# A change to a kernel

A Trainium2 kernel in raw Bass. Each change is traced through the code before it is run; then its result is given, and at the end why.

## The inputs

From the reference program:

~~~python
D_MODEL = 2048
BATCH = 1
SEQ = 256
DEPTH = 1
ATTN_WIDTH = D_MODEL // 2
SSM_WIDTH = D_MODEL - ATTN_WIDTH
HEAD_DIM = 128
N_HEADS = ATTN_WIDTH // HEAD_DIM
ROT_DIM = HEAD_DIM // 4
ROPE_THETA = 500000.0
DILATED_PATTERNS = ((128, 1), (512, 4), (2048, 16))
ATT_BLOCK = 128
SSM_GROUP = 16
N_SSM_GROUPS = SSM_WIDTH // SSM_GROUP
SSM_STATE = 64
DT_MIN = 1e-3
DT_MAX = 1e-1
D_FF = -(-8 * D_MODEL // (3 * 256)) * 256
IN_WIDTH = 3 * ATTN_WIDTH + SSM_WIDTH
RMS_EPS = 1e-6
N_MEM = 256
LRU_WIDTH = D_MODEL
LRU_BLOCKS = 16
LRU_BLOCK_DIM = LRU_WIDTH // LRU_BLOCKS
CONV_WIDTH = 4
LRU_C = 8.0
N_Q_HEADS = 16
N_KV_HEADS = 4
Q_GROUP = N_Q_HEADS // N_KV_HEADS
WINDOW = 128
BLOCK = 128
N_X_HEADS = 4
X_HEAD_DIM = D_MODEL // N_X_HEADS
D_FF_2 = 4 * D_MODEL
N_BRANCH = 3
ROPE_THETA_2 = 10000.0
EPS = 1e-6
SPLITS = (LRU_WIDTH, LRU_WIDTH, N_Q_HEADS * HEAD_DIM, N_KV_HEADS * HEAD_DIM,
          N_KV_HEADS * HEAD_DIM, N_X_HEADS * X_HEAD_DIM, N_BRANCH * D_MODEL)
def setup_inputs(seed=0):
    out = dict(first_inputs(seed))
    for name, value in second_inputs(seed + 1).items():
        if name != "x":
            out[name + "_2"] = value
    return out
def setup_inputs(seed=0):
    import zlib
    import numpy as np
    out = dict(_drawn_inputs(seed))
    spreads = {}
    factors = {'norm1_g': 5.095,
     'a_re': 200.0,
     'log_dt': 2.679,
     'b_re': 12.067,
     'b_im': 12.04,
     'c_re': 11.556,
     'c_im': 12.088,
     'b_glu': 8.0,
     'norm2_g': 2.972,
     'norm_mem_2': 6.925,
     'br_f_2': 200.0,
     'bi_f_2': 190.862,
     'br_b_2': 200.0,
     'bi_b_2': 193.295,
     'attn_sink_2': 176.576,
     'conv_b_2': 8.0,
     'wr_f_2': 4.773,
     'wi_f_2': 2.736,
     'wr_b_2': 4.746,
     'wi_b_2': 2.699,
     'a_im': 3.06,
     'w_br_attn_2': 3.225}
    for name, (base, spread) in spreads.items():
        noise = np.random.default_rng([zlib.crc32(name.encode()), seed]).standard_normal(out[name].shape)
        drawn = base * np.exp(spread * noise) if base else spread * noise
        out[name] = __import__('jax').numpy.asarray(drawn.astype(out[name].dtype))
    for name, factor in factors.items():
        out[name] = (out[name] * factor).astype(out[name].dtype)
    return out
~~~

## The kernel

This version passes the check below. Parts that the changes do not touch are left out, as marked.

~~~python
import math
from contextlib import ExitStack
import numpy as np
import concourse.bass as bass
from concourse import mybir
D = 2048
T = 256
P = 128
KT = D // P
AW = 1024
HD = 128
H1 = AW // HD
# ... lines 13 to 17 left out
GC = 256
UNITS = 4
SLOTS = 8
RING = 4
# ... lines 22 to 28 left out
VEC = {}
# ... lines 30 to 35 left out
class At:
    def __init__(self, reg, k, c):
        self.reg, self.k, self.c = reg, k, c
    def __call__(self, mul=1, add=0):
        c = mul * self.c + add
        if self.reg is None:
            return c
        e = self.reg if mul * self.k == 1 else self.reg * (mul * self.k)
        return e + c if c > 0 else e - (-c) if c < 0 else e
    def plus(self, n):
        return At(self.reg, self.k, self.c + n)
    def before(self):
        return self.plus(-1)
    def times(self, n):
        return At(self.reg, self.k * n, self.c * n)
    def halved(self):
        return At(self.reg, self.k // 2, self.c // 2)
# ... lines 53 to 61 left out
        self.kt = w.shape[3] // GC
        self.first = Gemm.bodies_before
# ... lines 64 to 77 left out
def program(nc, A, out):
# ... lines 79 to 81 left out
    in_u = Gemm(A["w_in_u"], 2, unroll=2)
# ... lines 83 to 103 left out
    with ctx:
        def sb(name, shape, dt=f32):
            return ctx.enter_context(nc.sbuf_tensor(name, shape, dt))
        def sem(name):
            return ctx.enter_context(nc.semaphore(name))
        RAW = sb("weights", [P, RING, UNITS * GC])
        HI = sb("weights_hi", [P, RING, UNITS * GC], f32r)
        LO = sb("weights_lo", [P, RING, UNITS * GC], f32r)
# ... lines 112 to 116 left out
        ZP = sb("projections", [P, 2 * KT, T])
# ... lines 118 to 125 left out
        rms = sb("rms", [P, 2, T])
# ... lines 127 to 129 left out
        consts = sb("consts", [P, 4])
# ... lines 131 to 133 left out
        row_cols = sb("row_cols", [P, 8])
# ... lines 135 to 194 left out
        GP = ctx.enter_context(nc.psum_tensor("gemm_psum", [P, 4, 512], f32))
        bank_a = ctx.enter_context(nc.psum_tensor("bank_a", [P, 2, T], f32))
        bank_s = ctx.enter_context(nc.psum_tensor("bank_s", [P, 2, T], f32))
        bank_b = ctx.enter_context(nc.psum_tensor("bank_b", [P, 2, T], f32))
        bank_y = ctx.enter_context(nc.psum_tensor("bank_y", [P, 2, T], f32))
        last_rows = [GP[:, 2 + n, :].rearrange("p (a t) -> p a t", a=2) for n in range(2)]
        sum_banks = [(bank_a, bank_s), (bank_b, bank_y), last_rows, (bank_a, bank_s)]
        raw_in = [sem(f"raw_in{n}") for n in range(RING)]
        evac = [sem(f"evac{n}") for n in range(2)]
# ... lines 204 to 210 left out
        stage_in, row_sq, in_root, ident_in = sem("stage_in"), sem("row_sq"), sem("in_root"), sem("ident_in")
        pool_link, dve_link, act_link = sem("pool_link"), sem("dve_link"), sem("act_link")
        hi_done, lo_done, mm_done = sem("hi_done"), sem("lo_done"), sem("mm_done")
        angle_in, theta_done, angle_done, bbar_done = sem("angle_in"), sem("theta_done"), sem("angle_done"), sem("bbar_done")
# ... lines 215 to 218 left out
        cyc_done, frac_done, abs_done, trig_done = sem("cyc_done"), sem("frac_done"), sem("abs_done"), sem("trig_done")
# ... lines 220 to 240 left out
        up_lo = sem("up_lo")
        half_done, scaled, silu_scaled = sem("half_done"), sem("scaled"), sem("silu_scaled")
        ones_set = sem("ones_set")
# ... lines 244 to 250 stand in the diff
        def parts_loaded(eng, q, i, landed):
            wait(eng, bu_done, q(4, i - 1))
            step = in_scratch[ix(q()), 32 * i:32 * i + 32]
            for p, segments in enumerate((slice(0, 3, 2), slice(1, 4, 2), slice(0, 4, 3))):
# ... lines 255 to 258 left out
        def _(sp):
# ... lines 260 to 267 left out
            for g in stages:
                if g is mem_k:
                    sp.wait_ge(late_out, 32)
                for b, _ in g.stretches(sp, peel=g in (in_u, in_qk, out_attn)):
                    for j in range(SLOTS):
                        if g is in_u and b() == 0 and j < 4:
                            sp.dma_start(H[:, 4 * j:4 * j + 4, :], A["x"][:, 4 * j:4 * j + 4, :]).then_inc(x_in[j], 16)
                        wait(sp, lo_done, b(SLOTS, SLOTS * g.first + j - RING + 1))
                        sp.dma_start(RAW[:, j % RING:j % RING + 1, 0:g.kt * GC],
                                     g.w[ix(b(2, j // UNITS)), j % UNITS].rearrange("a p n -> p a n"))\
                          .then_inc(raw_in[j % RING], 16)
# ... lines 279 to 286 left out
            for n in range(8):
                sp.wait_ge(x_final, n + 1)
                cols = slice(512 * (n % 4), 512 * (n % 4) + 512)
                sp.dma_start(out[:, n // 4, cols], h_rows[:, n // 4, cols]).then_inc(stored, 16)
            sp.wait_ge(stored, 16 * 8)
        @block.tensor
        def _(pe):
            def first_of(b):
                return isinstance(b(), int) and b() == 0
            def rows(g, b, j, operands, squared=False, rows_before=False):
                bank = 2 * (b.c % 2)
# ... lines 298 to 305 left out
                xh, xl, off = operands
                pieces, at = [], j * g.kt * GC
                while at < (j + 1) * g.kt * GC:
                    size = min(512 - at % 512, (j + 1) * g.kt * GC - at)
# ... lines 310 to 323 stand in the diff
                wait(pe, lo_done, b(SLOTS, SLOTS * g.first + j + 1))
                if j % UNITS == 0 and rows_before:
                    pe.wait_ge(evac[0], g.first - 1 + p)
                    pe.wait_ge(evac[1], g.first - 1 + p)
                elif j % UNITS == 0:
                    wait(pe, evac[p], b(1, g.first))
                xh, xl, off = operands
                for n in range(2):
                    for k in range(g.kt):
                        kk = off + (j % UNITS) * g.kt + k
                        first, end = j % UNITS == 0 and k == 0, j % UNITS == UNITS - 1 and k == g.kt - 1
                        o = GP[:, 2 * p + n, 0:T]
                        if tokens_out:
                            cols = slice(k * GC, (k + 1) * GC)
                            wh, wl = HI[:, j % RING, cols], LO[:, j % RING, cols]
                            ah, al = xh[:, kk, n * P:(n + 1) * P], xl[:, kk, n * P:(n + 1) * P]
                            pe.matmul(o, ah, wh, start=first, stop=False)
                            pe.matmul(o, al, wh, start=False, stop=False)
                            mm = pe.matmul(o, ah, wl, start=False, stop=end)
                        else:
                            cols = slice(k * GC + n * P, k * GC + (n + 1) * P)
                            wh, wl = HI[:, j % RING, cols], LO[:, j % RING, cols]
                            pe.matmul(o, wh, xh[:, kk, :], start=first, stop=False)
                            pe.matmul(o, wh, xl[:, kk, :], start=False, stop=False)
                            mm = pe.matmul(o, wl, xh[:, kk, :], start=False, stop=end)
                mm.then_inc(mm_done, 1)
            def unit_pairs(g, b, j, rows_before):
                p = j // UNITS
                wait(pe, lo_done, b(SLOTS, SLOTS * g.first + j + 1))
                if j % UNITS == 0 and rows_before:
                    pe.wait_ge(evac[0], g.first - 1 + p)
# ... lines 355 to 367 stand in the diff
                wait(pe, pq_done, q(4, i))
                if i < 2 and isinstance(q(), int) and q() == 0:
                    pe.wait_ge(first_parts[i], 48)
                else:
                    wait(pe, parts_in[i % 2], q(96, 48 * (i // 2)))
                for n in range(2):
                    mm = pe.matmul(bank_b[:, n, :], in_parts[:, i % 2, n * P:(n + 1) * P], in_parts[:, i % 2, T:2 * T],
                                   start=True, stop=True)
                mm.then_inc(bu_done, 1)
            def ssm_out(q, i):
# ... lines 378 to 382 left out
                pe.matmul(o, c_stage[:, 0, 32 * i:32 * i + 32], state_h[:, 0, :], start=True, stop=False)
                pe.matmul(o, c_stage[:, 1, 32 * i:32 * i + 32], state_h[:, 1, :], start=False, stop=True)\
# ... lines 385 to 391 stand in the diff
                        ssm_out(q, 1)
                    elif not (isinstance(q(), int) and q() == 0):
# ... lines 394 to 398 left out
            def attention(slot, h):
# ... lines 400 to 404 left out
                if slot == 4:
                    wait(pe, rope_done, h(1, 1))
                    wait(pe, pt_copied, h())
                    for n in range(2):
                        mm = pe.matmul(bank_s[:, n, :], qk_rot[:, 0, n * P:(n + 1) * P], qk_rot[:, 1, :],
                                       start=True, stop=True)
                    mm.then_inc(scores_done, 1)
            def turned(h):
                wait(pe, probs_done, h(1, 1))
                for kt in range(2):
                    for n in range(2):
                        mm = pe.transpose(bank_s[:, kt, n * P:(n + 1) * P], probs[:, n, kt * P:(kt + 1) * P],
                                          ident[:, :])
                mm.then_inc(pt_done, 1)
            def pv(h):
                wait(pe, vs_done, h(1, 1))
                wait(pe, ol_done, h())
                for kt in range(2):
                    mm = pe.matmul(bank_a[:, 0, :], v_stage[:, kt, :], probs_t[:, kt, :], start=kt == 0, stop=kt == 1)
                mm.then_inc(pv_done, 1)
            def rows_spread(n):
                pe.wait_ge(row_diag, n + 1)
                pe.matmul(bank_a[:, 0, :], ones[:, :], rms[:, 1, :], start=True, stop=True).then_inc(row_spread, 1)
# ... lines 428 to 433 stand in the diff
                        mm = pe.transpose(bank[:, q % 2, n * P:(n + 1) * P], b_bar[n][:, 4 * q:4 * q + 4, :], ident[:, :])
                mm.then_inc(bt_done, 1)
            def residual_turned(c, before, source):
# ... lines 437 to 443 left out
                for t in range(4):
                    bank = ((bank_a, bank_s), (bank_b, bank_y))[c % 2][t // 2]
                    for n in range(2):
                        mm = pe.transpose(bank[:, t % 2, n * P:(n + 1) * P], source[:, n, (4 * c + t) * P:(4 * c + t + 1) * P],
                                          ident[:, :])
                mm.then_inc(res_turned, 1)
# ... lines 450 to 452 left out
            x, u = (XH, XL, 0), (UH, UL, 0)
            for b, _ in in_u.stretches(pe, peel=True):
# ... lines 455 to 461 stand in the diff
                        input_weights_turned()
                    units(in_u, b, j, x)
# ... lines 464 to 533 left out
            def lru(slot, b, before):
                if slot == 3:
                    c = b.plus(before)
                    for n in range(2):
# ... lines 538 to 540 left out
                        for m in range(4):
                            mm = pe.matmul(banks[m // 2][:, m % 2, :], lru_weights[n][:, m, :], lru_xc[n],
                                           start=True, stop=True)
                        mm.then_inc(lru_mm, 1)
# ... lines 545 to 554 left out
            pe.wait_ge(row_copied, 2)
# ... lines 556 to 600 left out
            def memory(slot, b):
# ... lines 602 to 610 left out
                if slot == 3 and half == 1:
# ... lines 612 to 616 left out
                    mm.then_inc(pt_done, 1)
                if slot == 5 and half == 1:
                    wait(pe, pt_copied, h(1, HEADS + 1))
                    for d in range(4):
                        bank = (bank_b, bank_y)[d // 2]
                        for kt in range(2):
                            mm = pe.matmul(bank[:, d % 2, :], mv[:, 2 * (d // 2) + kt, (d % 2) * P:(d % 2 + 1) * P],
                                           m_probs_t[:, kt, :], start=kt == 0, stop=kt == 1)
                    mm.then_inc(pv_done, 1)
            def merged_turn(c):
# ... lines 627 to 629 left out
                for t in range(4):
                    bank = ((bank_a, bank_s), (bank_b, bank_y))[c % 2][t // 2]
                    for n in range(2):
                        mm = pe.transpose(bank[:, t % 2, n * P:(n + 1) * P], merged[:, n, (4 * c + t) * P:(4 * c + t + 1) * P],
                                          ident[:, :])
                mm.then_inc(merged_turned, 1)
# ... lines 636 to 658 left out
            def sum_turned(c):
# ... lines 660 to 662 left out
                for t in range(4):
                    bank = sum_banks[c][t // 2]
                    for n in range(2):
                        mm = pe.transpose(bank[:, t % 2, n * P:(n + 1) * P],
                                          h_rows[:, n, (4 * c + t) * P:(4 * c + t + 1) * P], ident[:, :])
                mm.then_inc(z_turned, 1)
            for n, (up, down) in enumerate(ffn2):
                for b, _ in up.stretches(pe, peel=True):
                    for j in range(SLOTS):
                        if n == 0 and first_of(b):
# ... lines 673 to 681 left out
                            if j == 7:
                                pe.wait_ge(row_diag, 5)
                                pe.wait_ge(pre_lo, 4)
                                pe.matmul(bank_a[:, 0, :], ones[:, :], rms[:, 1, :], start=True, stop=True).then_inc(row_spread, 1)
# ... lines 686 to 710 left out
        def _(act):
# ... lines 712 to 715 left out
                act.wait_ge(act_link, links[0])
            def upper(g, b, j):
                wait(act, raw_in[j % RING], b(32, 32 * g.first + 16 * (j // RING) + 16))
# ... lines 719 to 731 stand in the diff
                pass
            act.wait_ge(vecs_in, 16)
            act.activation(small[:, 0, :], vec("log_dt"), ACT.Exp).then_inc(angle_in, 1)
            def upper_and_x(g, b, j):
                if b() == 0 and j < 4:
                    act.wait_ge(x_in[j], 16)
                    for k in range(4 * j, 4 * j + 4):
                        ins = act.activation(XH[:, k, :], H[:, k, :], ACT.Copy, scale=vec("norm1", k, 1))
# ... lines 740 to 750 left out
            def rows_staged(name, staged):
                for t in range(2):
                    act.dma_start(staged[:, t, :], A[name][:, t, :]).then_inc(stage_in, 16)
            def angles():
# ... lines 755 to 757 left out
                act.activation(small[:, 8, :], small[:, 6, :], ACT.Sin, scale=TWO_PI)
                act.activation(small[:, 9, :], small[:, 7, :], ACT.Sin, scale=-TWO_PI, bias=consts[:, 1:2])\
                   .then_inc(angle_done, 1)
            def tables_started():
                act.dma_start(steps[:, :], A["steps"]).then_inc(tabs_in, 16)
                act.dma_start(cos_sin[:, :, :], A["cos_sin"]).then_inc(tabs_in, 16)
                act.dma_start(masks[:, 0, :], A["masks1"]).then_inc(tabs_in, 16)
# ... lines 765 to 774 stand in the diff
                if slot == 3 and b() == 1:
                    act.wait_ge(bt_done, 1)
                    for n, bank in enumerate((bank_a, bank_s, bank_b, bank_y)):
                        ins = act.activation(UH[:, 2 * n:2 * n + 2, :], bank[:, :, :], ACT.Copy)
# ... lines 779 to 787 left out
            def input_upper(first):
                act.activation(UH[:, UT + first:UT + first + 4, :], ZP[:, first:first + 4, :], ACT.Copy).then_inc(uh_done, 1)
# ... lines 790 to 793 left out
            def tables(s, par):
# ... lines 795 to 798 left out
                act.activation(cos_t[par], acyc, ACT.Sin, scale=-TWO_PI, bias=consts[:, 1:2]).then_inc(trig_done, 1)
# ... lines 800 to 802 left out
            def attention(slot, h):
# ... lines 804 to 808 left out
                if slot == 6:
                    wait(act, nmax_done, h(1, 1))
                    for n in range(2):
                        ins = act.activation(probs[:, n, :], rot_tmp[:, n, :], ACT.Exp, scale=SCALE, bias=small[:, 20, n:n + 1],
                                             accum_out=small[:, 19, n:n + 1])
                    ins.then_inc(exp_done, 1)
                if slot == 7:
                    wait(act, rden_done, h(1, 1))
                    for n in range(2):
                        ins = act.activation(probs[:, n, :], probs[:, n, :], ACT.Copy, scale=small[:, 18, n:n + 1])
# ... lines 819 to 826 left out
            def qk_events(slot, b):
                ssm(slot, b, 0)
                if b() == 0 and slot == 0:
                    act.wait_ge(evac[1], in_u.first + 2)
                    input_upper(4)
                if b() == 0 and slot == 1:
                    input_out(3, 8, 4, UH, late_out, uh_done)
                if b() == 0 and slot == 2:
                    input_out(2, 8, 4, UL, late_out, ul_done)
# ... lines 836 to 842 stand in the diff
                if slot == 7:
                    act.wait_ge(parts_out, 64)
                    if b() == 2:
                        act.wait_ge(late_out, 32)
                    act.wait_ge(mem_in[b()], 16)
                    for k in range(4 * b(), 4 * b() + 4):
                        ins = act.activation(UH[:, k, :], mem_raw[b()][:, k % 4, :], ACT.Copy, scale=vec("mem", k, 1))
# ... lines 850 to 868 left out
            def gelu_part(start, stop):
                act.wait_ge(yt_done, stop)
                link(act.activation(ZP[:, start:stop, :], ZP[:, start:stop, :], ACT.Gelu_apprx_tanh))
                act.activation(XH[:, UT + start:UT + stop, :], ZP[:, start:stop, :], ACT.Copy).then_inc(yh_done, 1)
# ... lines 873 to 893 left out
            def glu_events(slot, b):
                if slot in (3, 7):
                    gidx = 2 * b() + slot // 4
                    act.wait_ge(mm_done, SLOTS * (glu.first + b()) + slot + 1)
                    for n in range(2):
                        ins = act.activation(ZP[:, UT + 2 * gidx + n, :], GP[:, 2 * (slot // 4) + n, 0:T], ACT.Sigmoid,
                                             bias=vec("b_glu", 2 * gidx + n, 1))
# ... lines 901 to 906 left out
            def residual_hi(c, before, gain):
                act.wait_ge(res_turned, before + c + 1)
                for t in range(4):
                    bank = ((bank_a, bank_s), (bank_b, bank_y))[c % 2][t // 2]
                    ins = act.activation(XH[:, 4 * c + t, :], bank[:, t % 2, :], ACT.Copy, scale=vec(gain, 4 * c + t, 1))
                ins.then_inc(res_hi, 1)
            def row_square(source, sums, n, b, count):
                act.wait_ge(h_sq, count)
                act.activation(acc[:, :, :].rearrange("p a t -> p (a t)"), source[:, n, 512 * b:512 * b + 512], ACT.Square,
                               accum_out=sums[:, n, b:b + 1]).then_inc(h_sq, 1)
# ... lines 917 to 928 left out
            def half_out(g, b, slot, dst):
                wait(act, mm_done, b(SLOTS, SLOTS * g.first + slot + 1))
                p = slot // 4
                act.activation(dst, GP[:, 2 * p:2 * p + 2, T:2 * T], ACT.Copy).then_inc(half_done, 1)
            def gated_upper(b, first):
                wait(act, act_gated, b(1, first + 1))
                act.activation(UH[:, ix(b(2), 2), :], ZP[:, 6:8, :], ACT.Copy).then_inc(act_hi, 1)
            def up_events(g, first):
                def f(slot, b):
                    if slot == 0 and first == 0 and isinstance(b(), int) and b() == 0:
                        act.wait_ge(h_summed, 1)
                        act.activation(row_cols[:, 2:4], row_cols[:, 0:2], ACT.Sqrt, scale=1.0 / D, bias=consts[:, 0:1]).then_inc(h_root, 1)
# ... lines 941 to 944 left out
                    if slot == 5:
                        wait(act, scaled, b(1, first + 1))
                        act.activation(ZP[:, 4:6, :], ZP[:, 2:4, :], ACT.Silu).then_inc(silu_done, 1)
# ... lines 948 to 964 left out
            def second_constants():
                act.wait_ge(turn_done, 1)
                link(act.activation(ang_tmp, ang, ACT.Abs))
                act.activation(cos_sin[0:64, 1, :], ang[0:64, :], ACT.Sin, scale=TWO_PI)
                act.activation(cos_sin[64:128, 1, :], ang[64:128, :], ACT.Sin, scale=-TWO_PI)
                act.activation(cos_sin[:, 0, :], ang_tmp, ACT.Sin, scale=-TWO_PI, bias=consts[:, 1:2])
            def lru_constants():
                link(act.activation(small[:, 0, :], vec("lam"), ACT.Abs))
                act.activation(small[:, 1, :], small[:, 0, :], ACT.Exp, scale=-1.0).then_inc(lam_exp, 1)
            done = 0
            for n, (up, down) in enumerate(ffn1):
# ... lines 976 to 981 left out
            def block_roots(slot):
                if slot == 0:
                    act.wait_ge(h_summed, 2)
# ... lines 985 to 991 stand in the diff
            def gelu_gate(b):
                wait(act, evac[0], b(1, lru_gate.first))
# ... lines 994 to 996 left out
            def lru(slot, b, before):
                c = b.plus(before)
                if slot == 3:
                    for n in range(2):
# ... lines 1001 to 1003 left out
                        for d in range(2):
                            act.activation(lru_a[n][:, d, :], banks[0][:, d, :], ACT.Sigmoid, bias=vec("br", c(2, 16 * d + n), 1))
                            ins = act.activation(lru_i[n][:, d, :], banks[1][:, d, :], ACT.Sigmoid, bias=vec("bi", c(2, 16 * d + n), 1))
# ... lines 1007 to 1019 left out
                if slot == 7:
                    for n in range(2):
                        wait(act, w_done, c(2, n + 1))
                        act.activation(lru_w[n], lru_w[n], ACT.Sqrt).then_inc(root_done, 1)
# ... lines 1024 to 1045 left out
            def local(slot, b):
                for n in range(2):
# ... lines 1048 to 1050 left out
                    if slot == 4 - 4 * n:
                        wait(act, nmax_done, h(1, H1 + 1))
                        for t in range(2):
                            act.activation(probs2[:, t, :], scores2[:, t, :], ACT.Exp, scale=SCALE, bias=small[:, 20, t:t + 1],
                                           accum_out=small[:, 19, t:t + 1])
                        act.activation(small[:, 19, 2:4], small[:, 20, 0:2], ACT.Exp, bias=vec("sink", h(), 1)).then_inc(exp_done, 1)
# ... lines 1057 to 1073 left out
            def memory(slot, b):
# ... lines 1075 to 1078 left out
                if slot == 0 and half == 1:
                    wait(act, nmax_done, h(1, HEADS + 1))
                    for t in range(2):
                        ins = act.activation(m_probs[:, t, :], m_probs[:, t, :], ACT.Exp, scale=M_SCALE, bias=small[:, 20, t:t + 1],
                                             accum_out=small[:, 19, t:t + 1])
# ... lines 1084 to 1091 left out
            def upper_chunk(src, hi, c):
                act.activation(hi[:, 4 * c:4 * c + 4, :], src[:, 4 * c:4 * c + 4, :], ACT.Copy).then_inc(op_hi, 1)
# ... lines 1094 to 1200 left out
        def _(dve):
# ... lines 1202 to 1206 left out
            def lower(g, b, j):
                wait(dve, hi_done, b(SLOTS, SLOTS * g.first + j + 1))
                cols = slice(0, g.kt * GC)
                dve.tensor_tensor(LO[:, j % RING, cols], RAW[:, j % RING, cols], HI[:, j % RING, cols].bitcast(f32),
                                  ALU.subtract).then_inc(lo_done, 1)
            def taken(g, b, slot):
                wait(dve, mm_done, b(SLOTS, SLOTS * g.first + slot + 1))
                return GP[:, 2 * (slot // 4):2 * (slot // 4) + 2, 0:T]
            def row(v):
                return v.unsqueeze(1).to_broadcast([P, 2, T])
            def row4(v):
                return v.unsqueeze(1).to_broadcast([P, 4, T])
# ... lines 1219 to 1265 left out
            def ssm_input_weights(first, stop):
                re, im = col(s_(13), 32), col(s_(14), 32)
                for n in range(first, stop):
                    if n == 0:
                        dve.wait_ge(b_in, 32)
                        tt(b_bar[0], b_raw[0], re, ALU.mult)
                    if n == 1:
                        tt(b_bar[1], b_raw[1], im, ALU.mult)
                    if n == 2:
                        tt(b_bar[0], b_bar[0], b_bar[1], ALU.subtract)
                    if n == 3:
                        tt(b_bar[1], b_raw[1], re, ALU.mult)
                    if n == 4:
                        tt(b_raw[0], b_raw[0], im, ALU.mult)
                    if n == 5:
                        dve.tensor_tensor(b_bar[1], b_bar[1], b_raw[0], ALU.add).then_inc(bbar_done, 1)
            def input_roots(n):
                dve.wait_ge(in_root, n + 1)
                dst = (rms_col[:, 0, :], row_cols[:, 6:8])[n]
                link(dve.reciprocal(dst, row_cols[:, 4 * n + 2:4 * n + 4]))
                dve.wait_ge(ident_in, 16)
                diagonal(dst).then_inc(row_diag, 1)
            def scaled_out(g, b, slot, dst):
                o = taken(g, b, slot)
                dve.tensor_tensor(dst, o, row(rms[:, 0, :]), ALU.mult).then_inc(evac[slot // 4], 1)
            def in_u_events(slot, b):
# ... lines 1292 to 1319 stand in the diff
                                  UH[:, UT + first:UT + first + 4, :].bitcast(f32), ALU.subtract).then_inc(ul_done, 1)
            def fractions(s):
                wait(dve, cyc_done, s(1, 1))
                dve.scalar_tensor_tensor(kcyc, kcyc, MAGIC, fcyc, ALU.subtract, ALU.subtract).then_inc(frac_done, 1)
            def rotate_in(s, par):
                wait(dve, bu_done, s(1, 1))
                wait(dve, trig_done, s(1, 1))
# ... lines 1327 to 1380 left out
                dve.tensor_tensor(XL[:, ix(h()), :], bank_a[:, 0:1, :], XH[:, ix(h()), :].bitcast(f32), ALU.subtract)\
                   .then_inc(ol_done, 1)
            def qk_events(slot, b):
# ... lines 1384 to 1390 stand in the diff
                    for k in range(4 * b(), 4 * b() + 4):
                        ins = dve.scalar_tensor_tensor(UL[:, k, :], mem_raw[b()][:, k % 4, :], vec("mem", k, 1),
                                                       UH[:, k, :].bitcast(f32), ALU.mult, ALU.subtract)
                    ins.then_inc(ml_done, 1)
                if slot in (3, 7):
                    scaled_out(in_qk, b, slot, ZP[:, ix(b(4, 8 + 2 * (slot // 4)), 2), :])
            def v_events(slot, b):
                ssm(slot, b, 2)
                if slot == 7:
                    wait(dve, mm_done, b(SLOTS, SLOTS * (in_v.first + 1)))
                    for n in range(2):
                        dve.tensor_scalar(values[:, n, 512 * b():512 * b() + 512], GP[:, 2 * b() + n, :], rms_col[:, 0, n:n + 1], None,
                                          ALU.mult).then_inc(evac[n], 1)
            def mem_out(g, slot, b, factor):
                p = slot // 4
                o = taken(g, b, slot)
# ... lines 1407 to 1430 left out
            def residual_summed(g, b):
                o, cols = body_taken(g, b)
                for n in range(2):
                    dve.tensor_tensor(h_rows[:, n, cols], h_rows[:, n, cols], o[:, n, :], ALU.add).then_inc(evac[n], 1)
            def residual_lower(c, before, gain):
                dve.wait_ge(res_hi, before + c + 1)
                for t in range(4):
                    k = 4 * c + t
                    bank = ((bank_a, bank_s), (bank_b, bank_y))[c % 2][t // 2]
# ... lines 1440 to 1446 left out
            def spread_copied(n):
                dve.wait_ge(row_spread, n + 1)
                link(dve.tensor_copy(rms[:, 0, :], bank_a[:, 0, :]))
# ... lines 1450 to 1478 left out
            def glu_events(slot, b):
                if slot == 7:
                    dve.wait_ge(evac[1], glu.first + b() + 1)
                    t, y = slice(UT + 4 * b(), UT + 4 * b() + 4), slice(4 * b(), 4 * b() + 4)
                    dve.tensor_tensor(ZP[:, t, :], ZP[:, t, :], ZP[:, y, :], ALU.mult).then_inc(gated, 1)
                    dve.wait_ge(gh_done, b() + 1)
                    dve.tensor_tensor(UL[:, y, :], ZP[:, t, :], UH[:, y, :].bitcast(f32), ALU.subtract).then_inc(gl_done, 1)
# ... lines 1486 to 1492 left out
            def second_norm(slot):
                if slot == 0:
                    dve.wait_ge(h_sq, 8)
                    dve.tensor_reduce(row_cols[:, 0:2], row_sums[:, :, :], AX.X, ALU.add).then_inc(h_summed, 1)
                if slot == 1:
                    dve.wait_ge(h_root, 1)
                    link(dve.reciprocal(row_cols[:, 2:4], row_cols[:, 2:4]))
                    diagonal(row_cols[:, 2:4]).then_inc(row_diag, 1)
            def halves_added(b, slot, halves, dst, half):
                p = slot // 4
                wait(dve, half_done, b(2, halves + p + 1))
                dve.tensor_tensor(dst, GP[:, 2 * p:2 * p + 2, 0:T], half, ALU.add).then_inc(evac[p], 1)
            def product(g, b, first):
                wait(dve, evac[1], b(1, g.first + 1))
                wait(dve, silu_scaled, b(1, first + 1))
                dve.tensor_tensor(ZP[:, 6:8, :], ZP[:, 6:8, :], ZP[:, 4:6, :], ALU.mult).then_inc(act_gated, 1)
# ... lines 1509 to 1512 left out
            def up_events(g, first):
                def f(slot, b):
# ... lines 1515 to 1523 left out
                    if slot == 4:
# ... lines 1525 to 1527 left out
                        dve.tensor_tensor(ZP[:, 2:4, :], ZP[:, 2:4, :], row(rms[:, 0, :]), ALU.mult).then_inc(scaled, 1)
                    if slot == 6:
                        wait(dve, silu_done, b(1, first + 1))
                        dve.tensor_tensor(ZP[:, 4:6, :], ZP[:, 4:6, :], row(rms[:, 0, :]), ALU.mult).then_inc(silu_scaled, 1)
# ... lines 1532 to 1544 left out
            def last_down_events(slot, b):
                if isinstance(b(), int) and b() == 0:
                    last_of_up(slot, ffn1[2][0], ffn1[0][0].bodies + ffn1[1][0].bodies)
                if slot == 7:
# ... lines 1549 to 1551 left out
                    cols = slice(512 * b(), 512 * b() + 512)
# ... lines 1553 to 1590 left out
            for n, (up, down) in enumerate(ffn1):
# ... lines 1592 to 1597 left out
            def block_norms(slot):
                if slot == 0:
                    dve.wait_ge(h_sq, 24)
                    dve.tensor_reduce(row_cols[:, 0:2], row_sums[:, :, :], AX.X, ALU.add)
                    link(dve.tensor_reduce(row_cols[:, 4:6], row_sums2[:, :, :], AX.X, ALU.add))
                    dve.memset(small[:, 23, 4:5], 0.0).then_inc(h_summed, 1)
                if slot == 1:
                    dve.wait_ge(h_root, 2)
                    link(dve.reciprocal(row_cols[:, 2:4], row_cols[:, 2:4]))
# ... lines 1607 to 1613 stand in the diff
                if slot == 3:
                    spread_copied(3)
                    dve.memset(small[:, 23, 5:6], 0.0).then_inc(row_copied, 2)
            def lru_in_events(slot, b):
                if isinstance(b(), int) and b() == 0:
                    block_norms(slot)
                if slot in (3, 7):
                    scaled_out(lru_in, b, slot, xr[:, ix(b(4, 2 * (slot // 4)), 2), :])
            def lru(slot, b, before):
                c = b.plus(before)
                if slot == 0:
                    for n in range(2):
                        src = xr[:, ix(c(2, n)), :].rearrange("p a t -> p (a t)")
# ... lines 1627 to 1630 left out
                        dve.tensor_scalar(v, src, tap(1), vec("conv_b", c(2, n), 1), ALU.mult, ALU.add).then_inc(conv_step, 1)
                        wait(dve, conv_step, c(6, 3 * n + 1))
                        dve.scalar_tensor_tensor(v[:, 1:T], src[:, 0:T - 1], tap(0), v[:, 1:T], ALU.mult, ALU.add).then_inc(conv_step, 1)
                        wait(dve, conv_step, c(6, 3 * n + 2))
                        dve.scalar_tensor_tensor(v[:, 0:T - 1], src[:, 1:T], tap(2), v[:, 0:T - 1], ALU.mult, ALU.add).then_inc(conv_step, 1)
                        wait(dve, conv_step, c(6, 3 * n + 3))
                        dve.scalar_tensor_tensor(v[:, 0:T - 2], src[:, 2:T], tap(3), v[:, 0:T - 2], ALU.mult, ALU.add).then_inc(conv_done, 1)
# ... lines 1638 to 1667 left out
            def v2_events(slot, b):
                if slot in (3, 7):
                    o, p = taken(in_v2, b, slot), slot // 4
                    dve.tensor_tensor(v2[:, :, GC * p:GC * p + GC], o, col(rms_col[:, 0, :]), ALU.mult).then_inc(evac[p], 1)
# ... lines 1672 to 1854 left out
            def clipped(g, b, p):
                wait(dve, evac[p], b(1, g.first + 1))
                dve.scalar_tensor_tensor(up_space, up_space, 0.0, row(rms[:, 0, :]), ALU.max, ALU.mult).then_inc(scaled, 1)
# ... lines 1858 to 1861 left out
            def down2_events(g, n, up):
                def f(slot, b):
# ... lines 1864 to 1867 left out
                    if slot == 7:
                        o, cols = body_taken(g, b)
# ... lines 1870 to 1900 left out
            for n in range(8):
                residual_added(n // 4, slice(512 * (n % 4), 512 * (n % 4) + 512)).then_inc(x_final, 1)
        @block.gpsimd
        def _(pool):
# ... lines 1905 to 1913 left out
            def cycles(s):
                pool.tensor_tensor(fcyc, steps[:, :], small[:, 6, ix(s())].to_broadcast([P, T]), ALU.mult).then_inc(cyc_half, 1)
                wait(pool, cyc_half, s(1, 1))
                pool.tensor_tensor(kcyc, fcyc, consts[:, 2:3].to_broadcast([P, T]), ALU.add).then_inc(cyc_done, 1)
            def pair(q, i, last=False, last_but_one=False):
# ... lines 1919 to 1928 left out
                if not (last or last_but_one):
                    wait(pool, trig_done, s(1, 2))
                    cycles(s.plus(2))
# ... lines 1932 to 1942 stand in the diff
                for i in range(4):
                    pair(At(r, 1, 0), i)
            for i in range(4):
                pair(At(None, 0, UT - 1), i, last=i == 3, last_but_one=i == 2)
# ... lines 1947 to 1951 left out
            def lru(c, gelus, last=False):
# ... lines 1953 to 1955 left out
                if not last:
# ... lines 1957 to 1992 left out
def tiled(w):
    k, n = w.shape
    kt = k // P // UNITS
# ... lines 1996 to 2050 left out
    cols = []
# ... lines 2052 to 2100 left out
~~~

## The check

Each version is built for the chip and then run in the instruction-level simulator with its race detector on. The run must end, and the outputs must be finite and agree with the reference within bounds. A version can fail by a data race, a semaphore race, a deadlock, NaN or inf, wrong values, a read of memory that it has not written, or a refusal by the build. The simulator fills memory that was never written with NaN and refuses most reads of bytes that still belong to an earlier tile.

## Change 1, to the kernel above

~~~diff
--- before.py
+++ after.py
@@ -244,7 +244,7 @@
         x_rows_in, final_in, rows_in, y_sq = sem("x_rows_in"), sem("final_in"), sem("rows_in"), sem("y_sq")
         h_sq, hg_done, res_turned, h_summed = sem("h_sq"), sem("hg_done"), sem("res_turned"), sem("h_summed")
         h_root, row_diag, row_spread, h_scaled = sem("h_root"), sem("row_diag"), sem("row_spread"), sem("h_scaled")
-        mix_var, mix_root, row_copied = sem("mix_var"), sem("mix_root"), sem("row_copied")
+        mix_var, row_copied, u_scaled = sem("mix_var"), sem("row_copied"), sem("u_scaled")
         y_summed, y_root, z_done, z_turned = sem("y_summed"), sem("y_root"), sem("z_done"), sem("z_turned")
         bias_in, merged_turned = sem("bias_in"), sem("merged_turned")
         z_sq, z_root = sem("z_sq"), sem("z_root")
@@ -310,14 +310,12 @@
                     pieces.append((at // 512, at % 512, size, at - j * g.kt * GC))
                     at += size
                 last = SLOTS * g.kt * GC // 512 - 1
-                for n in range(2):
-                    for k, col0, size, src in pieces:
-                        wh, wl = HI[:, j % RING, src:src + size], LO[:, j % RING, src:src + size]
-                        ah, al = xh[:, off + k, n * P:(n + 1) * P], xl[:, off + k, n * P:(n + 1) * P]
-                        o = GP[:, bank + n, col0:col0 + size]
-                        pe.matmul(o, ah, wh, start=k == 0, stop=False)
-                        pe.matmul(o, al, wh, start=False, stop=False)
-                        mm = pe.matmul(o, ah, wl, start=False, stop=k == last)
+                for k, col0, size, src in pieces:
+                    wh, wl = HI[:, j % RING, src:src + size], LO[:, j % RING, src:src + size]
+                    for part, (a, w) in enumerate(((xh, wh), (xl, wh), (xh, wl))):
+                        for n in range(2):
+                            mm = pe.matmul(GP[:, bank + n, col0:col0 + size], a[:, off + k, n * P:(n + 1) * P], w,
+                                           start=k == 0 and part == 0, stop=k == last and part == 2)
                 mm.then_inc(mm_done, 1)
             def units(g, b, j, operands, tokens_out=False, rows_before=False):
                 p = j // UNITS
@@ -355,13 +353,15 @@
                     pe.wait_ge(evac[1], g.first - 1 + p)
                 elif j % UNITS == 0:
                     wait(pe, evac[p], b(1, g.first))
-                for n in range(2):
-                    for k in range(g.kt):
-                        kk = (j % UNITS) * g.kt + k
-                        first, end = j % UNITS == 0 and k == 0, j % UNITS == UNITS - 1 and k == g.kt - 1
+                for k in range(g.kt):
+                    kk = (j % UNITS) * g.kt + k
+                    first, end = j % UNITS == 0 and k == 0, j % UNITS == UNITS - 1 and k == g.kt - 1
+                    for n in range(2):
                         cols = slice(k * GC + n * P, k * GC + (n + 1) * P)
                         pe.matmul(GP[:, 2 * p + n, :], HI[:, j % RING, cols], XS[:, kk, :, :].rearrange("p a t -> p (a t)"),
                                   start=first, stop=False)
+                    for n in range(2):
+                        cols = slice(k * GC + n * P, k * GC + (n + 1) * P)
                         mm = pe.matmul(GP[:, 2 * p + n, 0:T], LO[:, j % RING, cols], XS[:, kk, 0, :], start=False, stop=end)
                 mm.then_inc(mm_done, 1)
             def ssm_in(q, i):
@@ -385,7 +385,7 @@
                   .then_inc(y_done, 1)
             def ssm(slot, b, q0):
                 q, half = b.halved().plus(q0), b.c % 2
-                if slot == 0:
+                if slot == (2 if isinstance(b(), int) and b() == 0 and q0 == 0 else 0):
                     ssm_in(q, 2 * half)
                 if slot == 2:
                     if half:
@@ -428,6 +428,7 @@
             def input_weights_turned():
                 pe.wait_ge(ident_in, 16)
                 pe.wait_ge(bbar_done, 1)
+                pe.wait_ge(u_scaled, 1)
                 for q in range(UT):
                     bank = (bank_a, bank_s, bank_b, bank_y)[q // 2]
                     for n in range(2):
@@ -455,7 +456,7 @@
                 for j in range(SLOTS):
                     if b() == 0 and j < 4:
                         pe.wait_ge(xl_done, j + 1)
-                    if b() == 0 and j == 7:
+                    if b() == 1 and j == 2:
                         pe.wait_ge(ones_set, 1)
                         rows_spread(0)
                     if b() == 1 and j == 3:
@@ -719,13 +720,13 @@
                 wait(act, mm_done, b(SLOTS, SLOTS * g.first + j - RING + 1))
                 act.activation(HI[:, j % RING, 0:g.kt * GC], RAW[:, j % RING, 0:g.kt * GC], ACT.Copy)\
                    .then_inc(hi_done, 1)
-            def row_roots(n):
+            def row_squares(n, t):
                 act.wait_ge(stage_in, 32 * n + 32)
                 staged = (stage_rows, h_rows)[n]
-                for t in range(2):
-                    ins = act.activation(staged[:, t, :], staged[:, t, :], ACT.Square, accum_out=row_cols[:, 4 * n + t:4 * n + t + 1])
-                ins.then_inc(row_sq, 1)
-                act.wait_ge(row_sq, n + 1)
+                act.activation(staged[:, t, :], staged[:, t, :], ACT.Square, accum_out=row_cols[:, 4 * n + t:4 * n + t + 1])\
+                   .then_inc(row_sq, 1)
+            def row_roots(n):
+                act.wait_ge(row_sq, 2 * n + 2)
                 act.activation(row_cols[:, 4 * n + 2:4 * n + 4], row_cols[:, 4 * n:4 * n + 2], ACT.Sqrt, scale=1.0 / D, bias=consts[:, 0:1])\
                    .then_inc(in_root, 1)
             def nothing(slot, b):
@@ -765,10 +766,12 @@
             def mem_loaded(n):
                 act.dma_start(mem_raw[n], A["mem"][:, 4 * n:4 * n + 4, :]).then_inc(mem_in[n], 16)
             def in_u_events(slot, b):
-                if slot == 3 and b() == 0:
+                if slot in (3, 4) and b() == 0:
+                    row_squares(0, slot - 3)
+                if slot == 5 and b() == 0:
                     row_roots(0)
                 if slot == 0 and b() == 1:
-                    act.wait_ge(evac[1], in_u.first + 1)
+                    act.wait_ge(u_scaled, 1)
                     input_upper(0)
                 if slot == 1 and b() == 1:
                     input_out(3, 8, 0, UH, parts_out, uh_done)
@@ -836,7 +839,9 @@
                 if b() == 0 and slot == 4:
                     act.wait_ge(xl_done, 4)
                     rows_staged("mem_rows", h_rows)
-                if b() == 1 and slot == 3:
+                if b() == 1 and slot in (3, 4):
+                    row_squares(1, slot - 3)
+                if b() == 1 and slot == 5:
                     row_roots(1)
                 if slot == 5 and b() < 3:
                     mem_loaded(b() + 1)
@@ -985,7 +990,7 @@
                     act.activation(row_cols[:, 2:4], row_cols[:, 0:2], ACT.Sqrt, scale=1.0 / D, bias=consts[:, 0:1]).then_inc(h_root, 1)
                 if slot == 1:
                     act.wait_ge(mix_var, 1)
-                    act.activation(row_cols[:, 6:8], row_cols[:, 4:6], ACT.Sqrt, scale=1.0 / D, bias=consts[:, 0:1]).then_inc(mix_root, 1)
+                    act.activation(row_cols[:, 6:8], row_cols[:, 4:6], ACT.Sqrt, scale=1.0 / D, bias=consts[:, 0:1]).then_inc(h_root, 1)
                 if slot in (3, 4):
                     n = slot - 3
                     act.activation(h_rows[:, n, :], hg_rows[:, n, :], ACT.Copy, scale=row_cols[:, 2 + n:3 + n]).then_inc(h_scaled, 1)
@@ -1292,28 +1297,34 @@
                 if b() == 0:
                     if slot == 1:
                         ssm_input()
+                    if slot in (3, 7):
+                        dve.tensor_copy(ZP[:, slot // 4 * 2:slot // 4 * 2 + 2, :], taken(in_u, b, slot))\
+                           .then_inc(evac[slot // 4], 1)
                     if slot == 4:
+                        ssm_input_weights(0, 2)
+                    if slot == 5:
+                        ssm_input_weights(2, 4)
+                    if slot == 6:
                         input_roots(0)
-                    if slot == 5:
-                        spread_copied(0)
-                        scaled_out(in_u, b, 3, ZP[:, 0:2, :])
-                        ssm_input_weights(0, 1)
-                    if slot == 6:
-                        ssm_input_weights(1, 3)
+                        ssm_input_weights(4, 5)
+                    if slot == 7:
+                        ssm_input_weights(5, 6)
                 if slot == 0 and b() == 1:
+                    spread_copied(0)
+                    for n in range(2):
+                        dve.wait_ge(evac[n], 1)
+                    dve.tensor_tensor(ZP[:, 0:4, :], ZP[:, 0:4, :], row4(rms[:, 0, :]), ALU.mult).then_inc(u_scaled, 1)
+                if slot == 1 and b() == 1:
                     input_lower(0)
-                    ssm_input_weights(4, 6)
                 if slot == 3 and b() == 1:
                     dve.wait_ge(bh_done, 1)
                     for n, bank in enumerate((bank_a, bank_s, bank_b, bank_y)):
                         t = slice(2 * n, 2 * n + 2)
                         ins = dve.tensor_tensor(UL[:, t, :], bank[:, :, :], UH[:, t, :].bitcast(f32), ALU.subtract)
                     ins.then_inc(bl_done, 1)
-                if slot == 7 or slot == 3 and b() == 1:
+                if slot in (3, 7) and b() == 1:
                     tile0 = 4 * b() + 2 * (slot // 4)
                     scaled_out(in_u, b, slot, ZP[:, tile0:tile0 + 2, :])
-                if slot == 7 and b() == 0:
-                    ssm_input_weights(3, 4)
             def input_lower(first):
                 dve.wait_ge(uh_done, first // 4 + 1)
                 dve.tensor_tensor(UL[:, UT + first:UT + first + 4, :], ZP[:, first:first + 4, :],
@@ -1384,7 +1395,7 @@
                 ssm(slot, b, 0)
                 if b() == 0 and slot == 1:
                     input_lower(4)
-                if b() == 1 and slot == 5:
+                if b() == 1 and slot == 7:
                     input_roots(1)
                 if slot == 7:
                     dve.wait_ge(mh_done, b() + 1)
@@ -1607,7 +1618,7 @@
                     tt(row_cols[:, 4:6], row_cols[:, 4:6], row_cols[:, 2:4], ALU.mult)
                     dve.tensor_tensor(row_cols[:, 4:6], row_cols[:, 4:6], row_cols[:, 2:4], ALU.mult).then_inc(mix_var, 1)
                 if slot == 2:
-                    dve.wait_ge(mix_root, 1)
+                    dve.wait_ge(h_root, 3)
                     link(dve.reciprocal(row_cols[:, 6:8], row_cols[:, 6:8]))
                     tt(rms_col[:, 0, :], row_cols[:, 6:8], row_cols[:, 2:4], ALU.mult)
                     diagonal(rms_col[:, 0, :]).then_inc(row_diag, 1)
@@ -1932,11 +1943,11 @@
             pool.wait_ge(tabs_in, 48)
             pool.wait_ge(bt_done, 1)
             cycles(At(None, 0, 0))
-            pool.wait_ge(trig_done, 1)
-            cycles(At(None, 0, 1))
             pool.wait_ge(parts_out, 64)
             for i in range(2):
                 parts_loaded(pool, At(None, 0, 0), i, first_parts)
+            pool.wait_ge(trig_done, 1)
+            cycles(At(None, 0, 1))
             for i in range(4):
                 pair(At(None, 0, 0), i)
             with pool.Fori(1, UT - 1) as r:
~~~

### Trace

1. The hunks in order.
   - Semaphores: `mix_root` goes, `u_scaled` comes.
   - `rows`: the loop becomes piece, part, n over GP banks `bank+n`.
   - `unit_pairs`: k becomes the outer loop and n the inner, over GP banks 2p+n.
   - PE `ssm`: the first `ssm_in` moves from slot 0 to slot 2 for b=0, q0=0 (bank_b).
   - `input_weights_turned`: also waits `u_scaled` 1.
   - `rows_spread(0)`: from body 0 j=7 to body 1 j=2 (bank_a).
   - ACT: `row_roots` is split into `row_squares` and `row_roots`, with `row_sq` counting 2 per n. In in_u these sit at slots 3, 4, 5, and `input_upper(0)` waits `u_scaled`. In qk body 1 they sit at slots 3, 4, 5.
   - The mix root increments `h_root`, and DVE waits for 3.
   - DVE in_u: unscaled copies to ZP 0:4, scaled later in one operation, with the weight steps regrouped.
   - `input_roots(1)`: slot 5 to slot 7.
   - Pool: `first_parts` loads go ahead of `cycles(1)`.

2. Does `rows` still accumulate correctly? For one bank the old order was k=0: xh·wh, xl·wh, xh·wl, then the next piece. The new parts are (xh,wh), (xl,wh), (xh,wl), with n alternating between separate banks, so each bank sees the same sequence. `start` is true at k==0, part 0, and `stop` at k==last, part 2, as before. The Trainium skill's PSUM page says first_mm clears bits only in its own bank. Neither bank's start touches the other. The last `mm` issued carries the increment, and that page says matmuls complete in program order.

3. `unit_pairs`: bank 2p gets HI at 512 columns, then LO at 0:T, for each k. `start=first` remains on the HI matmul at k=0 of the first unit. Bank 2p+1 starts separately, and `cols` is recomputed in the second n loop. Each bank's sequence is the old one.

4. Body 0 evacuation. At slots 3 and 7 DVE runs `tensor_copy(ZP..., taken(...))`, waiting for mm_done 4 and 8, then evac[0]=1 and evac[1]=1. PE body 1 waits `evac[p]` ≥ 1 at j=0 and j=4. Both are met by the copies. ZP 0:2 and 2:4 are written before the scaling, which waits both evacs.

5. Norm chain. ACT slot 3 squares row block 0, slot 4 block 1 (row_sq 1, 2), and slot 5 waits for 2 and then takes the root (in_root 1). For n=1 the wait is 4, after two more. All four printed increments come from ACT. Unprinted waits on `row_sq` cannot be checked. DVE slot 6 `input_roots(0)` gives row_diag 1. PE body 1 j=2 waits for it and for ones_set, and raises row_spread to 1.

6. Can DVE body 1 slot 0 deadlock? `spread_copied(0)` waits for row_spread 1. PE must first finish units j=0 and 1, which need lo_done 9 and 10, so lower(1) must already be issued when event 0 runs. The DVE loop is left out. The passing version decides it: its slot 5 event waited for a spread issued before units j=7, which needed lo_done 7, the lower of j=6. Event s is therefore preceded by lower(s+1) at least, exactly the distance now needed.

7. ACT has the matching question: event 0 of body 1 now waits `u_scaled`, which needs lower(1), hence hi_done 10 from upper(1). On the printed lines alone, the old wait on `evac[1]` does not settle that. Elsewhere, ACT `up_events` slot 0 waits for h_summed 1, which DVE `second_norm` slot 0 raises, and `block_roots` slot 0 waits for h_summed 2, raised by `block_norms` slot 0. If DVE issues lower(s+1) before event s, those waits could be met only where ACT issues upper(s+1) before its event s. The same lead serves here. The cycle does not form on this evidence, though the loop lines themselves are left out.

8. Bank_a. PE writes [:,0,:] at j=2, and DVE copies it with `link(...)` before the multiply. PE transposes into bank_a at j=3 only after `u_scaled`, raised by that later multiply. The linked copy is complete by then, so neither an overwrite nor a bank collision is left open. PE j=3 also needs bbar_done, raised in body 0 slot 7, earlier on DVE.

9. Is the scaled ZP safe? `row4(rms[:, 0, :])` has shape [P,4,T], matching ZP 0:4. The multiply is in place and same-shape, and rms comes through the linked copy. ACT's `input_upper(0)` waits `u_scaled`. DVE `input_lower(0)` at slot 1 waits uh_done 1, given at ACT slot 0. Body 1's outputs go to tiles 4:6 and 6:8, disjoint from 0:4.

10. Weight steps run 0,1 | 2,3 | 4 | 5, still in order. b_raw[0] is overwritten only at step 4, after step 0 read it, and step 3 uses b_raw[1]. `ssm_input()` at slot 1 precedes the new first use at slot 4, and `b_in` is waited at step 0.

11. The moved `ssm_in`. For q=0, half=0, slot 2: it issues with first_parts[0] ≥ 48, and the slot 2 ssm_out branch is skipped at q=0. For body 1, b()=1, so slot 0 remains. Could DVE's rotate_in wait too early? PE reaches slot 2 after units 0 and 1, whose lower steps precede DVE event 0 by step 6. If `ssm` were called after the units, a rotate at event 0 would need lower(2). The placement and the rotate slot are left out, so a small hang risk remains.

12. Pool: `cycles(0)`, then parts_out 64, two loads into separate in_parts halves, then trig_done 1 before `cycles(1)` overwrites fcyc. The overwrite guard is retained. parts_out comes from ACT's in_u output DMAs, which do not need cycle 1. `pair` still follows both.

13. qk body 1: squares at slots 3 and 4 wait for stage_in 64, the root is at 5, and `input_roots(1)` at 7 waits for in_root 2. ACT slot 5 precedes DVE slot 7. rms[:,1,:] is rewritten well after spread 0 read it. The PE use of diagonal 1 is unprinted.

14. h_root: the up events give 1, block slot 0 gives 2, block slot 1 gives 3. DVE waits for 2 at slot 1, raises mix_var, then waits for 3 at slot 2. The third increment itself waits for mix_var, so it cannot meet the earlier wait. One engine makes the printed increments in order.

15. Weighing. No data race or value change appears. The riskiest new access is the transpose into bank_a after the moved spread, closed by `pe.wait_ge(u_scaled, 1)`. The residual risk is a hang from the slot moves whose loops are not printed. The forecast is a pass.

Verdict before the run: it passes the check (chance of passing: 82 in 100).

### Result

The version passed the check. It also gave the right result on a Trainium2 chip.

## Why change 1 passed

A near version failed with a data race:

~~~text
PsumBankConflict: PSUM bank conflict (core 0): PE WRITE(bank_a) and the earlier DVE READ(bank_a) both use PSUM bank 4, partitions 0-31, and nothing orders them: the earlier instruction is DVE instruction #66 and engine PE is only synchronized with DVE instructions through #64.
Prior Instruction I-21063 : DVE TensorCopy wait:S[row_spread]>=1 out=[dt.float32@rms_set:[[512, 128], [1, 256]]] in=[dt.float32@bank_a_set:[[512, 128], [1, 256]]]  update:S[dve_link]++1
[cut]
~~~

From that version to this one:

~~~diff
--- before.py
+++ after.py
@@ -429,4 +429,5 @@
                 pe.wait_ge(ident_in, 16)
                 pe.wait_ge(bbar_done, 1)
+                pe.wait_ge(u_scaled, 1)
                 for q in range(UT):
                     bank = (bank_a, bank_s, bank_b, bank_y)[q // 2]
~~~

The easiest place to break is `bank_a`. In body 1 at j=2, `rows_spread(0)` writes it on PE. DVE reads it in `spread_copied(0)`, and at j=3 `input_weights_turned()` overwrites it with transposes.

Before the change, `ssm_input_weights(4, 6)` raised `bbar_done` in body 1 slot 0. That followed the linked spread copy on DVE, so `pe.wait_ge(bbar_done, 1)` also protected the copy. The change raises `bbar_done` in body 0 slot 7, ahead of the copy, so that wait no longer covers it.

The replacement is `pe.wait_ge(u_scaled, 1)`. DVE gives `u_scaled` on the multiply that reads `rms[:, 0, :]`, after the linked copy out of `bank_a`. The near version lacks only this wait. Its message names DVE instruction #66, the TensorCopy waiting `row_spread` ≥ 1, against a PE write of bank 4, with PE synchronized only through #64. The PE write is likely the first transposes at j=3.

The deciding rule comes from the message and the skill's PSUM page: accesses by two engines to one bank and quadrant must be ordered by a semaphore. The page adds that an overlap raises an error on the chip. The near version was not run there.

The trace in hindsight. The forecast was right. Step 8 decided it: the transposes wait for `u_scaled`, which DVE raises after the linked copy. It did not say that `bbar_done` used to carry this order. Steps 6 and 7 inferred the order of lower, upper and events from other waits because the loops are left out. Step 11 left the rotate slot open, and steps 5 and 13 noted unprinted uses. The completed run settles that none of these hangs.

To carry over. When an increment such as `bbar_done` moves earlier on its engine, list every older read it also ordered for its waiter, here the DVE read of `bank_a`, and check that another wait now covers each one.
